# A change to a kernel

A Trainium2 kernel in raw Bass. Each change is traced through the code before it is run; then its result is given, and at the end why.

## The inputs

From the reference program:

~~~python
D_MODEL = 1024
BATCH = 1
SEQ = 4096
DEPTH = 1
CHUNK = 64
D_MIX = D_MODEL
SB_HEADS = 8
SB_HEAD_DIM = 64
SB_WIDTH = SB_HEADS * SB_HEAD_DIM
LRU_WIDTH = D_MIX - SB_WIDTH
LRU_BLOCKS = 8
LRU_BLOCK_W = LRU_WIDTH // LRU_BLOCKS
CONV_W = 4
RG_C = 8.0
Q_BLOCK = 128
N_GROUPS = 4
EXPERTS_PER_GROUP = 8
N_EXPERTS = N_GROUPS * EXPERTS_PER_GROUP
TOP_K_FINE = 2
D_EXPERT = 512
EPS = 1e-6
IN_COLS = 3 * SB_WIDTH + 2 * LRU_WIDTH
kernel_name = "hymba_stickbreak_rglru_hiermoe"
_drawn_inputs = setup_inputs
def setup_inputs(seed: int = 0) -> dict:
    key = jax.random.key(seed)
    ks = jax.random.split(key, 24)
    f32 = jnp.float32
    nrm = lambda k, shp, fan: jax.random.normal(k, shp, f32) * (fan ** -0.5)
    u_dec = jax.random.uniform(ks[10], (LRU_WIDTH,), f32, 0.9, 0.999)
    a0 = u_dec ** (1.0 / RG_C)
    lam = jnp.log(a0) - jnp.log1p(-a0)
    return {
        "x": jax.random.normal(ks[0], (BATCH, SEQ, D_MODEL), f32),
        "norm1_g": 1.0 + 0.05 * jax.random.normal(ks[1], (D_MODEL,), f32),
        "w_in": nrm(ks[2], (D_MODEL, IN_COLS), D_MODEL),
        "conv_w": nrm(ks[3], (CONV_W, LRU_WIDTH), CONV_W),
        "conv_b": 0.02 * jax.random.normal(ks[4], (LRU_WIDTH,), f32),
        "w_rgate": nrm(ks[5], (LRU_BLOCKS, LRU_BLOCK_W, LRU_BLOCK_W), LRU_BLOCK_W),
        "b_rgate": 0.02 * jax.random.normal(ks[6], (LRU_WIDTH,), f32),
        "w_igate": nrm(ks[7], (LRU_BLOCKS, LRU_BLOCK_W, LRU_BLOCK_W), LRU_BLOCK_W),
        "b_igate": 0.02 * jax.random.normal(ks[8], (LRU_WIDTH,), f32),
        "lam": lam,
        "sb_norm_g": 1.0 + 0.05 * jax.random.normal(ks[9], (SB_WIDTH,), f32),
        "lru_norm_g": 1.0 + 0.05 * jax.random.normal(ks[11], (LRU_WIDTH,), f32),
        "w_out": nrm(ks[12], (D_MIX, D_MODEL), D_MIX),
        "norm2_g": 1.0 + 0.05 * jax.random.normal(ks[13], (D_MODEL,), f32),
        "w_group": nrm(ks[14], (D_MODEL, N_GROUPS), D_MODEL),
        "b_group": 0.01 * jax.random.normal(ks[15], (N_GROUPS,), f32),
        "w_fine": nrm(ks[16], (D_MODEL, N_EXPERTS), D_MODEL),
        "b_fine": 0.01 * jax.random.normal(ks[17], (N_EXPERTS,), f32),
        "w_e_gate": nrm(ks[18], (N_EXPERTS, D_MODEL, D_EXPERT), D_MODEL),
        "w_e_up": nrm(ks[19], (N_EXPERTS, D_MODEL, D_EXPERT), D_MODEL),
        "w_e_down": nrm(ks[20], (N_EXPERTS, D_EXPERT, D_MODEL), D_EXPERT),
        "final_g": 1.0 + 0.05 * jax.random.normal(ks[21], (D_MODEL,), f32),
    }
def setup_inputs(seed=0):
    import zlib
    import numpy as np
    out = dict(_drawn_inputs(seed))
    spreads = {}
    factors = {'b_rgate': 6.326, 'b_igate': 5.089, 'b_group': 58.7, 'b_fine': 5.428}
    for name, (base, spread) in spreads.items():
        noise = np.random.default_rng([zlib.crc32(name.encode()), seed]).standard_normal(out[name].shape)
        drawn = base * np.exp(spread * noise) if base else spread * noise
        out[name] = __import__('jax').numpy.asarray(drawn.astype(out[name].dtype))
    for name, factor in factors.items():
        out[name] = (out[name] * factor).astype(out[name].dtype)
    return out
~~~

## The kernel

This version passes the check below. Parts that the changes do not touch are left out, as marked.

~~~python
from contextlib import ExitStack
import numpy as np
import concourse.bass as bass
from concourse import mybir
F32 = mybir.dt.float32
F32R = mybir.dt.float32r
BF16 = mybir.dt.bfloat16
I32 = mybir.dt.int32
U32 = mybir.dt.uint32
ALU = mybir.AluOpType
ACT = mybir.ActivationFunctionType
AX = mybir.AxisListType
P = 128
D = 1024
S = 4096
DC = D // P
GT = 512
NG = S // GT
TT = GT // P
NT = S // P
HD = 64
# ... lines 22 to 33 left out
TOPK = 2
# ... lines 35 to 41 left out
def alloc(nc, ctx):
# ... lines 43 to 51 left out
    sb = lambda name, shape, dt=F32: ctx.enter_context(nc.sbuf_tensor(name, shape, dt))
    ps = lambda name, shape, dt=F32: ctx.enter_context(nc.psum_tensor(name, shape, dt))
    return sb, ps, sem
def hold(engine, k, semaphore, value):
    engine.wait_ge(semaphore, value)
    engine.sem_inc(k.passed, 1)
def f32(ap):
    return ap.bitcast(F32)
def constants(nc, k, io):
    with ExitStack() as ctx:
        sb, ps, sem = alloc(nc, ctx)
# ... lines 63 to 65 left out
        def _(pool):
            nc.gpsimd.memset(k.ident[:], 0.0)
# ... lines 68 to 74 left out
            for m in (k.ident, k.ident_bf):
# ... lines 76 to 95 left out
        def _(dve):
            dve.wait_ge(selected, 1)
            nc.vector.tensor_copy(k.ident_r[:], k.ident[:]).then_inc(filled, 1)
            dve.wait_ge(filled, 2)
class NormedGroups:
    def __init__(self, nc, k, io, sb, ps, sem, tag, normed=False):
        self.nc, self.k, self.io, self.normed = nc, k, io, normed
        self.x = sb(tag + "x", [P, TT, D])
        self.junk = sb(tag + "junk", [P, D])
        self.sumsq = sb(tag + "sumsq", [P, TT])
        self.rms = sb(tag + "rms", [P, TT])
        self.hi = sb(tag + "u_hi", [P, DC, GT], F32R)
        self.lo = sb(tag + "u_lo", [P, DC, GT], F32R)
        self.tr = [ps(f"{tag}tr{i}", [P, GT]) for i in range(2)]
        self.x_loaded = [sem(f"{tag}x_loaded{t}") for t in range(TT)]
# ... lines 111 to 117 left out
    def load(self, sp, G):
        for t in range(TT):
            sp.dma_start(self.x[:, t, :], self.io.x[bass.ds(G * GT + t * P, P), :]).then_inc(self.x_loaded[t], 16)
    def load_after(self, sp, G):
        hold(sp, self.k, self.transposed, G * DC + DC)
        self.load(sp, G + 1)
    def norm(self, act, G):
        nc = self.nc
        for t in range(TT):
            act.wait_ge(self.x_loaded[t], G * 16 + 16)
            if t > 0:
                act.wait_ge(self.squared, G * TT + t)
            nc.scalar.activation(self.junk[:], self.x[:, t, :], ACT.Square,
                                 accum_out=self.sumsq[:, t:t + 1]).then_inc(self.squared, 1)
        act.wait_ge(self.squared, G * TT + TT)
        nc.scalar.activation(self.rms[:], self.sumsq[:], ACT.Sqrt, scale=1.0 / D,
                             bias=self.k.eps[:]).then_inc(self.rms_ready, 1)
    def scale(self, dve, G):
        nc = self.nc
        if not self.normed:
            dve.wait_ge(self.rms_ready, G + 1)
            nc.vector.reciprocal(self.k.rinv[:, bass.ds(G * TT, TT)], self.rms[:]).then_inc(self.rinv_ready, 1)
            dve.wait_ge(self.rinv_ready, G + 1)
        for t in range(TT):
            if self.normed:
                dve.wait_ge(self.x_loaded[t], G * 16 + 16)
            nc.vector.tensor_scalar(self.x[:, t, :], self.x[:, t, :], self.k.rinv[:, bass.ds(G * TT + t, 1)], None,
                                    ALU.mult).then_inc(self.x_scaled, 1)
    def transpose(self, pe, G, c):
        nc = self.nc
        if c == 0:
            pe.wait_ge(self.x_scaled, G * TT + TT)
        pe.wait_ge(self.lo_ready, G * DC + c + 1)
        for t in range(TT):
            last = nc.tensor.transpose(self.tr[c % 2][:, t * P:(t + 1) * P], self.x[:, t, c * P:(c + 1) * P],
                                       self.k.ident[:])
        last.then_inc(self.transposed, 1)
    def high(self, act, G, chunks=range(DC)):
        nc = self.nc
        for c in chunks:
            act.wait_ge(self.transposed, G * DC + c + 1)
            nc.scalar.activation(self.hi[:, c, :], self.tr[c % 2][:], ACT.Copy,
                                 scale=self.k.g_norm1[:, c:c + 1]).then_inc(self.hi_ready, 1)
    def low(self, dve, G, chunks=range(DC)):
        nc = self.nc
        for c in chunks:
            dve.wait_ge(self.hi_ready, G * DC + c + 1)
            nc.vector.scalar_tensor_tensor(self.lo[:, c, :], self.tr[c % 2][:], self.k.g_norm1[:, c:c + 1],
                                           f32(self.hi[:, c, :]), ALU.mult, ALU.subtract).then_inc(self.lo_ready, 1)
    def product(self, pe, G, bank, weights, col, chunks):
        nc = self.nc
        for c in chunks:
            pe.wait_ge(self.lo_ready, G * DC + c + 3)
            for n, (w, u) in enumerate(((weights.hi, self.hi), (weights.hi, self.lo), (weights.lo, self.hi))):
# ... lines 172 to 185 left out
class SplitWeights:
    def __init__(self, nc, src, cols, sb, sem, tag, gain=None):
        self.nc, self.src, self.gain = nc, src, gain
        self.hi = sb(tag + "w_hi", [P, DC, cols], F32R)
        self.lo = sb(tag + "w_lo", [P, DC, cols], F32R)
# ... lines 191 to 201 left out
    def high(self, act, chunks=range(DC)):
        for c in chunks:
            act.wait_ge(self.arrived[c % 2], 16 * (c // 2 + 1))
            self.nc.scalar.activation(self.hi[:, c, :], self.raw[:, c % 2, :], ACT.Copy,
                                      scale=self.factor(c)).then_inc(self.high_ready, 1)
    def low(self, dve, chunks=range(DC)):
        for c in chunks:
            dve.wait_ge(self.high_ready, c + 1)
            self.nc.vector.scalar_tensor_tensor(self.lo[:, c, :], self.raw[:, c % 2, :], self.factor(c),
# ... lines 211 to 219 left out
def qkv(nc, k, io):
    with ExitStack() as outer:
        sb, ps, sem = alloc(nc, outer)
        weights = SplitWeights(nc, io.w_in[:, 0:3 * W_SB], 3 * W_SB, sb, sem, "qkv_")
        with ExitStack() as ctx:
            sb, ps, sem = alloc(nc, ctx)
            ug = NormedGroups(nc, k, io, sb, ps, sem, "qkv_")
            out = [ps(f"qkv_out{i}", [P, GT]) for i in range(4)]
            dv_tr = [ps(f"qkv_dv_tr{i}", [P, GT]) for i in range(2)]
# ... lines 229 to 257 left out
            def _(pe):
                with pe.Fori(0, NG) as G:
# ... lines 260 to 267 left out
                    for j in range(NP):
                        pe.wait_ge(dv_ready, G * NP + j + 1)
                        pe.wait_ge(dv_staged, G * NP + j + 1)
                        for b in range(TT):
                            last = nc.tensor.transpose(dv_tr[j % 2][:, b * P:(b + 1) * P],
                                                       dv[:, j, b * P:(b + 1) * P], k.ident[:])
# ... lines 274 to 277 left out
            def split_high(act, G, m):
                act.wait_ge(qk_done, G * 8 + m + 1)
                act.wait_ge(qk_stored[m % 4], G * 64 + (m // 4) * 32 + 32)
                nc.scalar.activation(st_hi[m % 4][:], out[m % 4][:], ACT.Copy).then_inc(qk_high, 1)
            def act_group(act, G, last):
                for j in range(NP):
                    act.wait_ge(v_done, G * NP + j + 1)
                    act.wait_ge(v_carried, G * NP + j + 1)
                    nc.scalar.activation(v[:, j, 1:GT + 1], out[j][:], ACT.Copy).then_inc(v_copied, 1)
# ... lines 287 to 290 left out
                for j in range(NP):
                    act.wait_ge(dv_transposed, G * NP + j + NP + 1)
                    act.wait_ge(dv_stored[j % 2], G * 32 + (j // 2) * 16 + 16)
                    nc.scalar.activation(st_dv[j % 2][:], dv_tr[j % 2][:], ACT.Copy).then_inc(dv_staged, 1)
# ... lines 295 to 309 left out
            def dve_group(dve, G, last):
                for j in range(NP):
# ... lines 312 to 315 left out
                    nc.vector.tensor_copy(k.v_last[:, bass.ds(G * TT + j * NT, TT)], v[:, j, P::P])
# ... lines 317 to 338 left out
            def store_qk(sp, G, m):
                dst_hi, dst_lo = (io.q_hi, io.q_lo) if m < 4 else (io.k_hi, io.k_lo)
                hold(sp, k, qk_low, G * 8 + m + 5)
                rows = slice((m % 4) * P, (m % 4 + 1) * P)
                sp.dma_start(dst_hi[rows, bass.ds(G * GT, GT)], f32(st_hi[m % 4][:])).then_inc(qk_stored[m % 4], 16)
                sp.dma_start(dst_lo[rows, bass.ds(G * GT, GT)], f32(st_lo[m % 4][:])).then_inc(qk_stored[m % 4], 16)
            def sp_group(sp, G, last):
# ... lines 346 to 349 left out
                for j in range(NP):
                    hold(sp, k, dv_staged, G * NP + j + 3)
                    dst = io.dv[bass.ds(G * GT, GT), j * P:(j + 1) * P].rearrange("(b p) c -> p b c", p=P)
                    sp.dma_start(dst, st_dv[j % 2][:].rearrange("p (b c) -> p b c", b=TT)).then_inc(dv_stored[j % 2], 16)
# ... lines 354 to 370 left out
def lru(nc, k, io):
    with ExitStack() as outer:
        sb, ps, sem = alloc(nc, outer)
# ... lines 374 to 377 left out
        with ExitStack() as ctx:
            sb, ps, sem = alloc(nc, ctx)
# ... lines 380 to 382 left out
            ug = NormedGroups(nc, k, io, sb, ps, sem, "lru_", normed=True)
            out = [ps(f"lru_out{i}", [P, GT]) for i in range(4)]
            gate_out = [ps(f"lru_gate_out{i}", [P, GT]) for i in range(2)]
# ... lines 386 to 422 left out
            def sp_stores(sp, G):
                for j in range(NL):
                    hold(sp, k, out_ready, G * NL + j + NL + 1)
# ... lines 426 to 428 left out
            def _(sp):
# ... lines 430 to 433 left out
                for n, src in enumerate((io.w_rgate, io.w_igate)):
                    for half in range(2):
                        lanes = slice(64 * half, 64 * half + 64)
                        sp.dma_start(gates[lanes, n, :, 64 * half:64 * half + 64],
# ... lines 438 to 465 left out
            def act_middle(act, G):
                for j in range(NL):
                    act.wait_ge(x_done, G * NL + j + 1)
                    act.wait_ge(x_carried, G * NL + j + 1)
                    nc.scalar.activation(xl[:, j, H:], out[j][:], ACT.Copy).then_inc(x_copied, 1)
# ... lines 471 to 537 left out
                    nc.vector.tensor_tensor_scan(h[:, j, :], a[:, j, :], sq[:, j, :], state[:, j:j + 1],
                                                 ALU.mult, ALU.add).then_inc(h_ready, 1)
                for j in range(NL):
                    dve.wait_ge(h_ready, G * NL + j + NL + 1)
                    nc.vector.tensor_copy(state[:, j:j + 1], h[:, j, GT - 1:GT]).then_inc(state_ready, 1)
                    nc.vector.tensor_tensor(sq[:, j, :], h[:, j, :], gelu[:, j, :], ALU.mult).then_inc(out_ready, 1)
            def dve_slope(dve):
                count = [0]
                def link(instruction):
                    count[0] += 1
                    instruction.then_inc(step, 1)
                    dve.wait_ge(step, count[0])
                link(nc.vector.tensor_scalar(w[:], k.lam[:], -1.0, None, ALU.mult))
                link(nc.vector.tensor_tensor(relu[:], k.lam[:], w[:], ALU.max))
                dve.wait_ge(exp_ready, 1)
                link(nc.vector.tensor_scalar(w[:], e[:], 2.0, None, ALU.add))
                link(nc.vector.reciprocal(w2[:], w[:]))
                link(nc.vector.tensor_tensor(w[:], w2[:], e[:], ALU.mult))
                link(nc.vector.tensor_tensor(w2[:], w[:], w[:], ALU.mult))
                terms = 10
                link(nc.vector.memset(acc[:], 1.0 / (2 * terms + 1)))
                for n in range(terms - 1, -1, -1):
                    link(nc.vector.tensor_tensor(e[:], acc[:], w2[:], ALU.mult))
                    link(nc.vector.tensor_scalar(acc[:], e[:], 1.0 / (2 * n + 1), None, ALU.add))
                link(nc.vector.tensor_tensor(e[:], acc[:], w[:], ALU.mult))
                link(nc.vector.tensor_scalar(w[:], e[:], -2.0 * RG_C, None, ALU.mult))
                link(nc.vector.tensor_scalar(relu[:], k.lam[:], 0.0, RG_C, ALU.min, ALU.mult))
                link(nc.vector.tensor_tensor(slope[:], relu[:], w[:], ALU.add))
                link(nc.vector.tensor_scalar(neg_slope[:], slope[:], -1.0, None, ALU.mult))
                dve.sem_inc(slope_ready, 1)
            @block.vector
            def _(dve):
                dve_slope(dve)
                nc.vector.memset(xl[:], 0.0).then_inc(zeroed, 1)
                nc.vector.memset(state[:], 0.0).then_inc(zeroed, 1)
                dve.wait_ge(zeroed, 2)
                dve.sem_inc(x_carried, NL)
                dve.sem_inc(state_ready, NL)
                dve.sem_inc(ug.lo_ready, 2)
                dve.sem_inc(g_ready, NL)
                dve.sem_inc(out_ready, NL)
                dve.sem_inc(r_ready, 1)
                dve.sem_inc(i_ready, 1)
                dve.sem_inc(th_ready, NL)
                dve.sem_inc(h_ready, NL)
                dve.sem_inc(in_ready, NL)
                dve.sem_inc(ix_ready, NL)
                ug.scale(dve, 0)
                first_low(dve, weights, ug)
                dve_middle(dve, 0, False)
                with dve.Fori(1, NG - 1) as G:
                    ug.low(dve, G)
                    dve_tail(dve, G - 1)
                    dve_middle(dve, G, False)
                ug.low(dve, NG - 1)
                dve_tail(dve, NG - 2)
                dve_middle(dve, NG - 1, True)
                dve_tail(dve, NG - 1)
            @block.gpsimd
            def _(pool):
                nc.gpsimd.memset(gates[:], 0.0).then_inc(cleared, 1)
                with pool.Fori(0, NG) as G:
                    for j in range(NL):
                        pool.wait_ge(a_ready, G * NL + j + 1)
                        pool.wait_ge(stored[j], G * 16 + 16)
                        nc.gpsimd.tensor_tensor(sq[:, j, :], a[:, j, :], a[:, j, :], ALU.mult).then_inc(sq_ready, 1)
                    for j in range(NL):
                        pool.wait_ge(m_ready, G * NL + j + 1)
                        pool.wait_ge(ix_ready, G * NL + j + NL + 1)
                        nc.gpsimd.tensor_tensor(sq[:, j, :], th[:, j, :], ig[:, j, :], ALU.mult).then_inc(in_ready, 1)
def attention(nc, k, io):
    units = [(G, c) for G in range(NG - 1, -1, -1) for c in range(G, -1, -1)]
    U = len(units)
    K = 4 * U
    SCORE_LEAD, TURN_LEAD = 8, 2
    scale = HD ** -0.5
    with ExitStack() as ctx:
        sb, ps, sem = alloc(nc, ctx)
        q_hi, q_lo = sb("att_q_hi", [P, S], F32R), sb("att_q_lo", [P, S], F32R)
        k_hi, k_lo = sb("att_k_hi", [P, S], F32R), sb("att_k_lo", [P, S], F32R)
        dv = sb("att_dv", [P, NT, P])
        stay = sb("att_stay", [P, 4, 2 * GT])
        R = sb("att_R", [P, 3, 2, TT, GT])
        RT = sb("att_RT", [P, 2, 4, GT])
        stage = sb("att_stage", [P, 2, GT])
        z = [ps(f"att_z{i}", [P, 2 * GT]) for i in range(2)]
        rt = [ps(f"att_rt{i}", [P, GT]) for i in range(2)]
        out = [ps(f"att_out{i}", [P, GT]) for i in range(2)]
        chunk_loaded = [sem(f"att_chunk_loaded{g}") for g in range(NG)]
        z_done = sem("att_z_done")
        stay_ready = sem("att_stay_ready")
        scanned = sem("att_scanned")
        rt_done = [sem(f"att_rt_done{h}") for h in range(2)]
        rt_copied = [sem(f"att_rt_copied{h}") for h in range(2)]
        av_done = sem("att_av_done")
        out_copied = sem("att_out_copied")
        stored = [sem(f"att_stored{i}") for i in range(2)]
        LOADS = 5
        block = ctx.enter_context(nc.Block())
        def unit_of(step):
            G, c = units[step % K // 4]
            return G, c, step % 4
        def bank_of(G):
            return (NG - 1 - G) % 2
        def load_pair(sp, hp, g, pairs):
            cols = slice(g * GT, (g + 1) * GT)
            for dst, src in pairs:
                sp.dma_start(f32(dst[:, cols]), src[bass.ds(hp * P, P), cols]).then_inc(chunk_loaded[g], 16)
        def load_queries(sp, hp, g):
            load_pair(sp, hp, g, ((q_hi, io.q_hi), (q_lo, io.q_lo)))
        def load_keys(sp, hp, g):
            load_pair(sp, hp, g, ((k_hi, io.k_hi), (k_lo, io.k_lo)))
            cols = slice(g * GT, (g + 1) * GT)
            sp.dma_start(dv[:, g * TT:(g + 1) * TT, :],
                         io.dv[cols, bass.ds(hp * P, P)].rearrange("(t p) c -> p t c", p=P)).then_inc(chunk_loaded[g], 16)
        @block.sync
        def _(sp):
            for g in range(NG - 1, -1, -1):
                load_keys(sp, 0, g)
                load_queries(sp, 0, g)
            with sp.Fori(1, NP) as hp:
                for g in range(NG - 1, -1, -1):
                    hold(sp, k, av_done, 4 + (hp - 1) * K + 4 * (units.index((g, g)) + 1))
                    load_keys(sp, hp, g)
                    if g > 0:
                        hold(sp, k, av_done, 4 + (hp - 1) * K + 4 * (units.index((g, 0)) + 1))
                    load_queries(sp, hp, g)
        def keys_of(c, G, qt):
            return (qt + 1) * P if c == G else GT
        def query_start(c, G, s):
            return s * P if c == G else 0
        def scores(pe, hp, step):
            G, c, s = unit_of(step)
            if s == 0 and (c == G or G == NG - 1):
                pe.wait_ge(chunk_loaded[c], (hp + step // K) * 16 * LOADS + 16 * LOADS)
            for t in (step, step + 1):
                qt = t % 4
                width = keys_of(c, G, qt)
                keys, rows = slice(c * GT, c * GT + width), slice(G * GT + qt * P, G * GT + (qt + 1) * P)
                pe.wait_ge(stay_ready, hp * K + t + 1)
                for n, (a, b) in enumerate(((q_hi, k_hi), (q_lo, k_hi), (q_hi, k_lo))):
                    for h in range(2):
                        lanes = slice(h * HD, (h + 1) * HD)
                        last = nc.tensor.matmul(z[t % 2][:, h * GT:h * GT + width], a[lanes, rows], b[lanes, keys],
                                                start=(n == 0), stop=(n == 2 and c != G))
                        if n == 2 and c != G:
                            last.then_inc(z_done, 1)
            if c == G:
                for t in (step, step + 1):
                    width = keys_of(c, G, t % 4)
                    for h in range(2):
                        nc.tensor.matmul(z[t % 2][:, h * GT + width - P:h * GT + width], k.ident_bf[:], k.mask[:],
                                         start=False, stop=True).then_inc(z_done, 1)
        def transposes(pe, hp, step):
            G, c, s = unit_of(step)
            n = step // 4
# ... lines 694 to 703 stand in the diff
                pe.wait_ge(out_copied, hp * NG + (NG - 1 - G) + 1)
            for h in range(2):
                pe.wait_ge(rt_copied[h], hp * K + step + 2)
            queries = slice(query_start(c, G, s), GT)
            for h in range(2):
                last = nc.tensor.matmul(out[bank_of(G)][h * HD:(h + 1) * HD, queries], dv[:, c * TT + s, h * HD:(h + 1) * HD],
                                        RT[:, h, s, queries], start=(c == G and s == 0), stop=(c == 0 and s == 3))
            last.then_inc(av_done, 1)
        def pe_pair(pe, hp, i, end):
            if 0 <= 2 * i + TURN_LEAD < end:
                transposes(pe, hp, 2 * i + TURN_LEAD)
            if 2 * i + SCORE_LEAD < end:
                scores(pe, hp, 2 * i + SCORE_LEAD)
            if 0 <= 2 * i + TURN_LEAD < end:
                transposes(pe, hp, 2 * i + TURN_LEAD + 1)
            if i >= 0:
                for step in (2 * i, 2 * i + 1):
                    values(pe, hp, step)
        def over_heads(engine, pair):
            for i in range(-SCORE_LEAD // 2, 0):
                pair(engine, 0, i, K)
            with engine.Fori(0, NP - 1) as hp:
                for i in range(K // 2):
                    pair(engine, hp, i, 2 * K)
            for i in range(K // 2):
                pair(engine, NP - 1, i, K)
        @block.tensor
        def _(pe):
            over_heads(pe, pe_pair)
        def sigmoids(act, hp, step):
            G, c, s = unit_of(step)
            act.wait_ge(z_done, hp * 2 * K + 2 * step + 2)
            act.wait_ge(scanned, hp * 2 * K + 2 * step + 2)
            width = keys_of(c, G, s)
            pair = lambda tile: tile.rearrange("p (h n) -> p h n", h=2)[:, :, 0:width]
            done = nc.scalar.activation(pair(stay[:, step % 4, :]), pair(z[step % 2][:]), ACT.Sigmoid, scale=-scale)
            done.then_inc(stay_ready, 1)
        def turned(act, hp, step):
            G, c, s = unit_of(step)
            queries = slice(query_start(c, G, s), GT)
            for h in range(2):
                act.wait_ge(rt_done[h], 12 + hp * K + step + 1)
                if h == 0:
                    act.wait_ge(av_done, hp * K + step + 1)
                nc.scalar.activation(RT[:, h, s, queries], rt[h][:, queries], ACT.Copy).then_inc(rt_copied[h], 1)
        def results(act, hp, step):
            G, c, s = unit_of(step)
            if s != 3 or c != 0:
                return
            j = NG - 1 - G
            act.wait_ge(av_done, 4 + hp * K + step + 1)
            act.wait_ge(stored[bank_of(G)], hp * 16 * (NG // 2) + 16 * (j // 2) + 16)
            for qt in range(TT):
                cols = slice(qt * P, (qt + 1) * P)
                done = nc.scalar.activation(stage[:, bank_of(G), cols], out[bank_of(G)][:, cols], ACT.Identity,
                                            bias=k.v_last[:, bass.ds(hp * NT + G * TT + qt, 1)])
            done.then_inc(out_copied, 1)
            act.wait_ge(out_copied, 2 + hp * NG + j + 1)
            act.dma_start(io.mix_t[bass.ds(hp * P, P), G * GT:(G + 1) * GT],
                          stage[:, bank_of(G), :]).then_inc(stored[bank_of(G)], 16)
        def act_pair(act, hp, i, end):
            for half in range(2):
                if 0 <= 2 * i + TURN_LEAD < end:
                    turned(act, hp, 2 * i + TURN_LEAD + half)
                if 2 * i + SCORE_LEAD < end:
                    sigmoids(act, hp, 2 * i + SCORE_LEAD + half)
            if i >= 0:
                results(act, hp, 2 * i + 1)
        @block.scalar
        def _(act):
            for s in stored:
                act.sem_inc(s, 16)
            over_heads(act, act_pair)
            for s in stored:
                act.wait_ge(s, 16 * (NP * NG // 2 + 1))
        def scans(dve, hp, step):
            G, c, s = unit_of(step)
            n = step // 4
            dve.wait_ge(stay_ready, 2 + hp * K + step + 1)
            width = keys_of(c, G, s)
            for h in range(2):
                dve.wait_ge(rt_done[h], hp * K + 4 * n + 4)
                if c == G:
                    initial = 1.0
                else:
                    dve.wait_ge(scanned, 8 + hp * 8 * U + 8 * (n - 1) + 2 * s + h + 1)
                    initial = R[:, (n - 1) % 3, h, s, 0:1]
                src = stay[:, step % 4, h * GT:h * GT + width]
                nc.vector.tensor_tensor_scan(R[:, n % 3, h, s, 0:width][:, ::-1], src[:, ::-1], src[:, ::-1],
                                             initial, ALU.mult, ALU.bypass).then_inc(scanned, 1)
        def dve_pair(dve, hp, i, end):
            for step in (2 * i, 2 * i + 1):
                if step + SCORE_LEAD < end:
                    scans(dve, hp, step + SCORE_LEAD)
        @block.vector
        def _(dve):
            dve.sem_inc(stay_ready, 2)
            dve.sem_inc(scanned, 8)
            dve.sem_inc(av_done, 4)
            dve.sem_inc(out_copied, 2)
            for h in range(2):
                dve.sem_inc(rt_done[h], 12)
                dve.sem_inc(rt_copied[h], 1)
            over_heads(dve, dve_pair)
def mix(nc, k, io):
    with ExitStack() as outer:
        sb, ps, sem = alloc(nc, outer)
        weights = SplitWeights(nc, io.w_out, D, sb, sem, "mix_", gain=k.g_mix)
        with ExitStack() as ctx:
            sb, ps, sem = alloc(nc, ctx)
            RING = 4
            NR = NGRP + NE
            w_router = sb("mix_w_router", [P, DC, NR])
            g_norm2 = sb("mix_g_norm2", [P, D])
            raw = sb("mix_raw", [P, RING, DC, P])
            hi = sb("mix_hi", [P, RING, DC, P], F32R)
            lo = sb("mix_lo", [P, RING, DC, P], F32R)
            sq = sb("mix_sq", [P, 2, DC, P])
            sq2 = sb("mix_sq2", [P, 2, DC // 2, P])
            x = sb("mix_x", [P, RING, D])
            h = sb("mix_h", [P, RING, D])
            u2 = sb("mix_u2", [P, RING, D])
            u2_t = sb("mix_u2_t", [P, 2, DC, P])
            junk = sb("mix_junk", [P, D])
            rms, rinv = sb("mix_rms", [P, 2]), sb("mix_rinv", [P, 2])
            sum2, rms2, rinv2 = sb("mix_sum2", [P, 1]), sb("mix_rms2", [P, 1]), sb("mix_rinv2", [P, 1])
            half_out = [[ps(f"mix_out{half}{n}", [P, GT]) for n in range(2)] for half in range(2)]
            sums = ps("mix_sums", [P, 2])
            tr = [ps(f"mix_tr{i}", [P, GT]) for i in range(2)]
            logits = ps("mix_logits", [P, NR])
            params = sem("mix_params")
            raw_loaded = [sem(f"mix_raw_loaded{i}") for i in range(RING)]
            x_loaded = [sem(f"mix_x_loaded{i}") for i in range(RING)]
            hi_ready = sem("mix_hi_ready")
            sq_ready = sem("mix_sq_ready")
            lo_ready = sem("mix_lo_ready")
            sq2_ready = sem("mix_sq2_ready")
            sums_done = sem("mix_sums_done")
            rms_ready = sem("mix_rms_ready")
            rinv_ready = sem("mix_rinv_ready")
            first_done = sem("mix_first_done")
            second_done = sem("mix_second_done")
            half_ready = sem("mix_half_ready")
            h_ready = sem("mix_h_ready")
            squared = sem("mix_squared")
            rms2_ready = sem("mix_rms2_ready")
            rinv2_ready = sem("mix_rinv2_ready")
            u2_ready = sem("mix_u2_ready")
            u2_transposed = sem("mix_u2_transposed")
            u2_t_ready = sem("mix_u2_t_ready")
            logits_done = sem("mix_logits_done")
            logits_ready = sem("mix_logits_ready")
            stored = [sem(f"mix_stored{i}") for i in range(RING)]
            block = ctx.enter_context(nc.Block())
            def groups(engine, group):
                group(engine, 0, True, False)
                with engine.Fori(1, NG - 1) as G:
                    group(engine, G, False, False)
                group(engine, NG - 1, False, True)
            def load(sp, G, t):
                T = G * RING + t
                sp.dma_start(raw[:, t, :, :], io.mix_t[:, bass.ds(T * P, P)].rearrange("(c p) s -> p c s", p=P)
                             ).then_inc(raw_loaded[t], 16)
                sp.dma_start(x[:, t, :], io.x[bass.ds(T * P, P), :]).then_inc(x_loaded[t], 16)
            def sp_group(sp, G, first, last):
                for t in range(RING):
                    T = G * RING + t
                    hold(sp, k, h_ready, T * 2 + 4)
                    if not last:
                        load(sp, G + 1, t)
                    hold(sp, k, u2_ready, T + 2)
# ... lines 875 to 891 left out
            def pool_group(pool, G, first, last):
# ... lines 893 to 901 left out
            def pe_transposes(pe, T, t):
                pe.wait_ge(u2_ready, T + 2)
                pe.wait_ge(u2_t_ready, T + 1)
                for c in range(DC):
                    last = nc.tensor.transpose(tr[c // 4][:, (c % 4) * P:(c % 4 + 1) * P], u2[:, t, c * P:(c + 1) * P],
                                               k.ident[:])
# ... lines 908 to 915 left out
            def pe_group(pe, G, first, last):
                for t in range(RING):
                    T = G * RING + t
                    before = not (first and t == 0)
# ... lines 920 to 927 left out
                    for half in range(2):
                        if not before:
                            pe.wait_ge(weights.low_ready, (half + 1) * DC // 2)
                        for n in range(2):
                            pe.wait_ge((half_ready, h_ready)[half], T * 2 + n + 1)
                            for c in range(half * NP, half * NP + NP):
                                for m, (a, w) in enumerate(((hi, weights.hi), (lo, weights.hi), (hi, weights.lo))):
# ... lines 935 to 949 left out
            def act_inputs(act, G, t):
# ... lines 951 to 953 left out
                nc.scalar.activation(hi[:, t, :, :], raw[:, t, :, :], ACT.Copy).then_inc(hi_ready, 1)
                act.wait_ge(sq2_ready, T + 1)
                nc.scalar.activation(sq[:, t % 2, :, :], raw[:, t, :, :], ACT.Square).then_inc(sq_ready, 1)
            def act_u2_t(act, T, t):
                act.wait_ge(u2_transposed, T + 1)
                act.wait_ge(logits_done, T + 1)
                for i in range(2):
                    end = nc.scalar.activation(u2_t[:, t % 2, 4 * i:4 * i + 4, :], tr[i][:].rearrange("p (c n) -> p c n", c=4), ACT.Copy)
                end.then_inc(u2_t_ready, 1)
            def act_group(act, G, first, last):
                for t in range(RING):
# ... lines 965 to 972 left out
                    if not (first and t == 0):
# ... lines 974 to 987 left out
            def dve_low(dve, G, t):
                T = G * RING + t
                dve.wait_ge(hi_ready, T + 1)
                nc.vector.tensor_tensor(lo[:, t, :, :], raw[:, t, :, :], f32(hi[:, t, :, :]), ALU.subtract).then_inc(lo_ready, 1)
# ... lines 992 to 994 left out
            def dve_group(dve, G, first, last):
                for t in range(RING):
# ... lines 997 to 1003 left out
                    for n in range(2):
                        cols = slice(n * GT, (n + 1) * GT)
# ... lines 1006 to 1012 left out
                    for n in range(2):
                        cols = slice(n * GT, (n + 1) * GT)
# ... lines 1015 to 1018 left out
                    if not (first and t == 0):
# ... lines 1020 to 1037 left out
class ExpertWeights:
    def __init__(self, nc, k, io, sb, sem):
# ... lines 1040 to 1044 left out
        self.lo = sb("ew_lo", [P, MATRICES, WM], F32R)
# ... lines 1046 to 1048 left out
    def load(self, sp, e):
        for m in range(MATRICES):
            if not isinstance(e, int):
                hold(sp, self.k, self.low_ready[m], e * PIECES)
# ... lines 1053 to 1056 left out
    def high(self, act, m, e):
        act.wait_ge(self.loaded[m], e * 16 + 16)
        for i in range(PIECES):
            cols = slice(i * WM // PIECES, (i + 1) * WM // PIECES)
            self.nc.scalar.activation(self.hi[:, m, cols], self.raw[:, m, cols], ACT.Copy).then_inc(self.high_ready[m], 1)
    def low(self, engine, m, e, pieces=range(PIECES)):
        for i in pieces:
            cols = slice(i * WM // PIECES, (i + 1) * WM // PIECES)
            engine.wait_ge(self.high_ready[m], e * PIECES + i + 1)
            engine.tensor_tensor(self.lo[:, m, cols], self.raw[:, m, cols], f32(self.hi[:, m, cols]),
                                 ALU.subtract).then_inc(self.low_ready[m], 1)
    def passes(self, a_hi, a_lo, m, chunks, col):
        row = WM // self.chunks[m]
        for a, w in ((a_hi, self.hi), (a_hi, self.lo), (a_lo, self.hi)):
            for c in chunks:
                yield a, a[:, c, :], w[:, m, c * row + col:c * row + col + GT]
def route(nc, k, io):
    with ExitStack() as ctx:
        sb, ps, sem = alloc(nc, ctx)
# ... lines 1076 to 1084 left out
        top, first = [small(f"top{i}") for i in range(TOPK)], [small(f"first{i}") for i in range(TOPK)]
# ... lines 1086 to 1089 left out
        both = sb("rt_both", [P, NT * NE], BF16)
        seg = sb("rt_seg", [P, NE, NT])
        sums = sb("rt_sums", [P, 2, NE * NT])
# ... lines 1093 to 1104 left out
        prefix = [ps(f"rt_prefix{i}", [P, GT]) for i in range(2)]
        total = [ps(f"rt_total{i}", [P, GT]) for i in range(2)]
        place = ps("rt_place", [P, WIDE])
        tables = ps("rt_tables", [1, 2 * P])
# ... lines 1109 to 1111 left out
        iota_ready, step, g_exp_ready, ratio_ready = sem("rt_iota_ready"), sem("rt_step"), sem("rt_g_exp_ready"), sem("rt_ratio_ready")
# ... lines 1113 to 1144 left out
        def _(pe):
# ... lines 1146 to 1151 left out
            for turn in range(TOPK * NT // BT):
                pe.wait_ge(hot_ready, turn + 1)
                for t in range(BT):
                    last = nc.tensor.matmul(place[:], lane_hot[:, turn % 2, t, :], row_hot[:, turn % 2, t, :],
                                            start=(turn == 0 and t == 0), stop=(turn == TOPK * NT // BT - 1 and t == BT - 1))
                last.then_inc(placed, 1)
            pe.wait_ge(facts_ready, 1)
            for i in range(2):
                last = nc.tensor.matmul(tables[0:1, i * P:(i + 1) * P], tile_facts[:, i:i + 1], k.ident[:], start=True, stop=True)
            last.then_inc(tables_done, 1)
        @block.vector
        def _(dve):
# ... lines 1164 to 1186 left out
            for c in range(TOPK):
# ... lines 1188 to 1190 left out
                link(V.tensor_reduce(first[c][:], cand[:], AX.X, ALU.min))
                link(V.tensor_tensor(hot[c], cand[:], spread(first[c][:], NE), ALU.is_equal))
# ... lines 1193 to 1233 left out
            for turn in range(TOPK * NT // BT):
                c, t = divmod(turn * BT, NT)
                if turn >= 2:
                    dve.wait_ge(placed, turn - 1)
                lanes, rows = lane_hot[:, turn % 2, :, :], row_hot[:, turn % 2, :, :]
                wide = lambda ap, n: ap.unsqueeze(2).to_broadcast([P, BT, n])
                numbers = lambda n: iota[:, 0:n].unsqueeze(1).to_broadcast([P, BT, n])
                link(V.tensor_tensor(lanes, wide(lane_f[:, c, t:t + BT], P), numbers(P), ALU.is_equal))
# ... lines 1242 to 1257 left out
def experts(nc, k, io):
    with ExitStack() as ctx:
        sb, ps, sem = alloc(nc, ctx)
# ... lines 1261 to 1268 left out
        gate, up = ps("ex_gate", [P, DE]), ps("ex_up", [P, DE])
        h_tr = [ps(f"ex_h_tr{i}", [P, GT])[:, 0:2 * P] for i in range(2)]
        x_tr = [ps(f"ex_x_tr{i}", [P, GT]) for i in range(2)]
        down = [ps(f"ex_down{i}", [P, GT]) for i in range(2)]
# ... lines 1273 to 1299 left out
        def _(pool):
# ... lines 1301 to 1306 left out
            with pool.Fori(0, tiles(pool)) as T:
                pool.wait_ge(x_transposed[1], T + 1)
                nc.gpsimd.tensor_copy(index[:], k.ids[:, bass.ds(T + 1, 1)]).then_inc(index_ready, 1)
                hold(pool, k, index_ready, T + 2)
                gather()
        def transpose_x(pe, half):
            for c in range(4):
                last = nc.tensor.transpose(x_tr[half][:, c * P:(c + 1) * P],
                                           xg[:, (4 * half + c) * P:(4 * half + c + 1) * P], k.ident[:])
            last.then_inc(x_transposed[half], 1)
        @block.tensor
        def _(pe):
# ... lines 1319 to 1321 left out
            with pe.Fori(0, tiles(pe)) as T:
# ... lines 1323 to 1335 left out
                for half in range(2):
                    pe.wait_ge(hidden_ready[half], T + 2)
                    for f in range(2 * half, 2 * half + 2):
                        last = nc.tensor.transpose(h_tr[half][:, (f % 2) * P:(f % 2 + 1) * P], hidden[:, f * P:(f + 1) * P],
                                                   k.ident[:])
# ... lines 1341 to 1351 left out
        def x_high(act, T, half):
            nc.scalar.activation(x_hi[:, 4 * half:4 * half + 4, :], x_tr[half][:].rearrange("p (c n) -> p c n", c=4),
                                 ACT.Copy).then_inc(x_hi_ready[half], 1)
        def x_low(dve, half):
            chunks = slice(4 * half, 4 * half + 4)
# ... lines 1357 to 1359 left out
        def _(act):
# ... lines 1361 to 1364 left out
            with act.Fori(0, tiles(act)) as T:
# ... lines 1366 to 1373 left out
                for half in range(2):
                    act.wait_ge(h_transposed[half], T + 2)
                    nc.scalar.activation(h_hi[:, 2 * half:2 * half + 2, :], h_tr[half].rearrange("p (f n) -> p f n", f=2),
                                         ACT.Copy).then_inc(h_hi_ready[half], 1)
# ... lines 1378 to 1385 left out
                nc.scalar.activation(y[:, 0:GT], down[0][:], ACT.Copy).then_inc(y_ready[0], 1)
# ... lines 1387 to 1392 left out
            hold(act, k, y_stored, n * 16 + 16)
        @block.vector
        def _(dve):
# ... lines 1396 to 1403 left out
            with dve.Fori(0, tiles(dve)) as T:
# ... lines 1405 to 1410 left out
                for half in range(2):
                    cols = slice(half * DE // 2, (half + 1) * DE // 2)
# ... lines 1413 to 1430 left out
def routed_experts(nc, k, io):
    with ExitStack() as ctx:
        sb, ps, sem = alloc(nc, ctx)
# ... lines 1434 to 1436 left out
def combine(nc, k, io):
    with ExitStack() as ctx:
        sb, ps, sem = alloc(nc, ctx)
        RING = 4
# ... lines 1441 to 1464 left out
        def sp_group(sp, G, first, last):
            for t in range(RING):
                T = G * RING + t
                hold(sp, k, sum_ready, T * 2 + 2)
                if not last:
                    load(sp, G + 1, t)
                hold(sp, k, out_ready, T + 2)
# ... lines 1472 to 1482 left out
        def pool_group(pool, G, first, last):
            for t in range(RING):
                T = G * RING + t
                if not first:
# ... lines 1487 to 1489 left out
                hold(pool, k, index_ready, T * 2 + 2)
# ... lines 1491 to 1496 left out
        def act_group(act, G, first, last):
# ... lines 1498 to 1509 left out
        def dve_group(dve, G, first, last):
# ... lines 1511 to 1534 left out
def build(nc, io):
# ... lines 1536 to 1543 left out
    with ExitStack() as ctx:
        sb, ps, sem = alloc(nc, ctx)
# ... lines 1546 to 1550 left out
        k.ident, k.ident_r, k.ident_bf = sb("ident", [P, P]), sb("ident_r", [P, P], F32R), sb("ident_bf", [P, P], BF16)
        k.before, k.ones_bf, k.ones = sb("before", [P, P], BF16), sb("ones_bf", [P, P], BF16), sb("ones", [P, 1])
# ... lines 1553 to 1591 left out
~~~

## The check

Each version is built for the chip and then run in the instruction-level simulator with its race detector on. The run must end, and the outputs must be finite and agree with the reference within bounds. A version can fail by a data race, a semaphore race, a deadlock, NaN or inf, wrong values, a read of memory that it has not written, or a refusal by the build. The simulator fills memory that was never written with NaN and refuses most reads of bytes that still belong to an earlier tile.

## Change 1, to the kernel above

~~~diff
--- before.py
+++ after.py
@@ -694,10 +694,16 @@
             for h in range(2):
                 pe.wait_ge(scanned, 8 + hp * 8 * U + 8 * n + 7 + h)
                 pe.wait_ge(rt_copied[h], hp * K + step + 1)
-                for qt in range(query_start(c, G, s) // P, TT):
-                    last = nc.tensor.transpose(rt[h][:, qt * P:(qt + 1) * P], R[:, n % 3, h, qt, s * P:(s + 1) * P],
-                                               k.ident[:])
-                last.then_inc(rt_done[h], 1)
+            first = query_start(c, G, s) // P
+            for qt in range(first, TT):
+                for turn in range(2):
+                    for h in range(2):
+                        lo = HD * (turn ^ h)
+                        lanes = slice(lo, lo + HD)
+                        last = nc.tensor.transpose(rt[h][:, qt * P + lo:qt * P + lo + HD],
+                                                   R[lanes, n % 3, h, qt, s * P:(s + 1) * P], k.ident[lanes, lanes])
+                        if qt == TT - 1 and turn == 1:
+                            last.then_inc(rt_done[h], 1)
         def values(pe, hp, step):
             G, c, s = unit_of(step)
             if c == G and s == 0:
~~~

### Trace

**Step 1. The diff.** One hunk, in `transposes` of `attention`, TensorE only.
- The four waits (`scanned`, `rt_copied[h]`, for h = 0 and 1) are kept, but all of them now come before the first transpose.
- Each 128×128 transpose becomes two transposes of `R[lanes, ...]` (64 partitions × 128 columns) with `k.ident[lanes, lanes]`, into 64 columns of `rt[h]`.
- The issue order becomes qt, turn, h, with `lo = HD * (turn ^ h)`.
- `rt_done[h]` is incremented at `qt == TT - 1 and turn == 1`.
- Touched: SBUF `R` and `k.ident`; PSUM `rt[0]` and `rt[1]`; semaphores `scanned`, `rt_copied`, `rt_done`. Nothing is allocated.

**Step 2. Shapes and operands.** HD = 64, P = 128.
- The input `R[lanes, n % 3, h, qt, s*P:(s+1)*P]` is [64, 128], so its transpose is [128, 64].
- The output `rt[h][:, qt*P + lo : qt*P + lo + HD]` is [128, 64] and matches.
- `k.ident[lanes, lanes]` is a diagonal block of the identity, hence a 64×64 identity.
- Both SBUF operands start at partition `lo`, which is 0 or 64, and the output starts at PSUM partition 0. The Trainium skill, "TensorE: Matmul & The Clock Gate", says the row of the tile position comes from where the operands start in SBUF and the column from where the output starts in PSUM, at 0/32/64/96. Tiles (0, 0) and (64, 0) satisfy that.
- All three operands are fp32. The largest column is 3·128 + 64 + 64 = 512, the edge of the tile.

**Step 3. Values.** Is every element still written at its old place? Before, `rt[h][key, qt*128 + q] = R[q, ..., key]` for q in 0..127. Now q = lo + j lands in column `qt*128 + lo + j`, the same column. For h = 0 the turns give lo = 0, 64. For h = 1 they give lo = 64, 0. Both halves are covered for each head. `first` equals the old loop start, so `turned` reads `rt[h][:, queries]` over the same written columns. On the diagonal with s = 2, qt runs 2..3, and `scans` wrote `R[..., qt, 0:width]` with width 384 and 512, which includes keys 256..383. The arithmetic is unchanged.

**Step 4. Counts on `rt_done`.** `first` is at most 3 (diagonal, s = 3), so qt = 3 always occurs and each head gets exactly one increment per step. `units` has 36 entries and K = 144. For hp = 0, `turned` waits for 12 + step + 1: 13 at step 0, 83 at step 70, 156 at step 143. The seed of 12 plus one increment per step gives those numbers. The increment sits on the last transpose issued into `rt[h]`. The same TensorE page says matmuls start and end in program order, so a single increment on the last one covers the earlier ones.

**Step 5. Can the hoisted waits deadlock?** The transposes of h = 0 now also wait for `rt_copied[1] >= step + 1` and `scanned >= 8 + 8n + 8`.
- `rt_copied[1]` is seeded with 1, so step 0 passes at once. At step t it needs `turned(t - 1)` for h = 1. That needs `rt_done[1]` of step t − 1, which is earlier on TensorE, and on its h = 0 half `av_done >= t`.
- With the seed of 4, that means `values(t - 5)`. At t = 2i + 3 this is `values(2i - 2)`, issued in pair i − 1. At t = 2i + 2 it is `values(2i - 3)`, earlier still.
- ScalarE order in pair i: turned(2i+2), sigmoids(2i+8), turned(2i+3), sigmoids(2i+9). `transposes(2i+3)` needs turned(2i+2), which comes first in the pair. `transposes(2i+2)` needs turned(2i+1), which stands behind sigmoids(2i+6), whose scores TensorE issued in pair i − 1.
- `scanned >= 8n + 16` is the scan of step 4n + 3, h = 1. `transposes(4n)` is in pair 2n − 1, and the scores and sigmoid of step 4n + 3 are in pair 2n − 3. The scan waits for `rt_done[h] >= 4n + 4`, which means transposes up to step 4n − 9.

Every wait points backwards, so no cycle forms.

**Step 6. Cross-engine order on `rt` and `R`.** ScalarE's copy of step t − 1 out of both banks is complete before any write of step t, by the two `rt_copied` waits. The copy of h = 0 at step t may overlap only the last transpose, which goes to `rt[1]`, a different bank. `scans` overwrites `R[:, n % 3]` after both `rt_done[h]` waits, each placed before its head's scan, and these cover all of TensorE's reads of unit n − 3.

**Step 7. TensorE neighbours in one bank.** `rt[h]` is [128, 512] fp32, 2048 bytes, which is one bank if aligned. The tiles allocated before it, z[0] and z[1], are 4096 bytes each. Issue order for step 0 (G = 7, c = 7, s = 0):

| # | qt | turn | h | row tile | bank | columns |
|---|---|---|---|---|---|---|
| 1 | 0 | 0 | 0 | 0 | rt[0] | 0:64 |
| 2 | 0 | 0 | 1 | 64 | rt[1] | 64:128 |
| 3 | 0 | 1 | 0 | 64 | rt[0] | 64:128 |
| 4 | 0 | 1 | 1 | 0 | rt[1] | 0:64 |
| 5 | 1 | 0 | 0 | 0 | rt[0] | 128:192 |

Do two different row tiles write one bank with nothing between them? Instruction 1 (rows 0–63) and instruction 3 (rows 64–127) both write `rt[0]`, on all 128 partitions and so in all four quadrants. Instructions 2 and 4 do the same to `rt[1]`. The loop holds no wait, and no increment before qt = 3.

The Trainium skill, "PSUM — Partial Sum Buffer", says different row tiles cannot access one bank at the same time and that software must synchronise them. It also reports a measured collision error for two such writes.

**Step 8. Does the interleave order them?** Instruction 3 shares its row tile with instruction 2, so it could at most be held until 2 leaves those rows. That 3 then cannot overlap 1 is a timing argument through a neighbour. The TensorE page gives program order for starts and for ends separately, with different row tiles starting about 4 ns apart. It does not state that a later start follows an earlier end. No semaphore joins 1 to 3, or 3 to 5.

The pattern in `scores` differs. There h picks both `lanes` and the bank (`z[...][:, h * GT:...]`), so each half-height row tile keeps to its own bank. In the change, each bank alternates row tiles every second instruction. That is the new hazard, and it occurs in every call of `transposes`.

**Step 9. Weighing.** Shapes, values, semaphore counts and cross-engine order all close (steps 2–6). One fault stays open: writes from row tiles 0 and 64 into the same bank of `rt[h]`, with only queue order between them. It is first met at instructions 1 and 3 of `transposes(pe, 0, 0)`. The `turn ^ h` pattern keeps directly adjacent instructions in different banks, so a detector that compares only neighbours, or that credits the chain through instruction 2, would let it pass. A build refusal of the 64-partition transpose is a smaller possibility. The forecast is a PSUM bank conflict reported as a data race, with a pass as the close alternative.

Verdict before the run: it fails with a data race (chance of passing: 42 in 100).

### Result

The version failed with a data race.

~~~text
PsumBankConflict: PSUM bank conflict (core 0): PE WRITE(att_rt0) and the earlier PE WRITE(att_rt0) both use PSUM bank 4, partitions 0-31, and nothing orders them: the earlier instruction is PE instruction #4589 and engine PE is only synchronized with PE instructions through #4576. PSUM collision: two Tensor Engine matmuls from different row tiles (stationary operands at SBUF partitions 0 and 64, tiling mode 64x128) write the same PSUM bank quadrant (partitions 0-127 and 0-127) without ordering. The PE array runs different row tiles of one tiling mode concurrently; on trn2 this is NRT error 1004 (PSUM_COLLISION) at 4 or more fp32 columns per matmul and silently wrong sums at 1-2 columns.
Prior Instruction I-3238 :  PE Matmult wait:S[att_rt_copied1]>=1 out=[dt.float32@att_rt0_set:[[512, 128], [1, 64]]] in=[dt.float32@ident_set:[[128, 64], [1, 64]], dt.float32@att_R_set:[[12288, 64], [1, 128]]] start_tensor_calc=True stop_tensor_calc=True is_transpose=True tile_size=(64, 128) tile_position=(0, 0) 
Current Instruction I-3240 :  PE Matmult out=[dt.float32@att_rt0_set+64:[[512, 128], [1, 64]]] in=[dt.float32@ident_set+8256:[[128, 64], [1, 64]], dt.float32@att_R_set+786432:[[12288, 64], [1, 128]]] start_tensor_calc=True stop_tensor_calc=True is_transpose=True tile_size=(64, 128) tile_position=(64, 0) 
~~~

## Trying a fix

Step 7 found this: its instructions 1 and 3 are I-3238 at tile position (0, 0) and I-3240 at (64, 0), both writing `att_rt0`, bank 4. PE is synchronized only through #4576, before #4589. A completion wait or an explicit drain must separate each bank's two row tiles.

~~~diff
--- before.py
+++ after.py
@@ -631,4 +631,5 @@
         rt_copied = [sem(f"att_rt_copied{h}") for h in range(2)]
         av_done = sem("att_av_done")
+        half_turned = sem("att_half_turned")
         out_copied = sem("att_out_copied")
         stored = [sem(f"att_stored{i}") for i in range(2)]
@@ -696,6 +697,8 @@
                 pe.wait_ge(rt_copied[h], hp * K + step + 1)
             first = query_start(c, G, s) // P
-            for qt in range(first, TT):
-                for turn in range(2):
+            for turn in range(2):
+                if turn == 1:
+                    pe.wait_ge(half_turned, hp * 2 * K + 2 * step + 2)
+                for qt in range(first, TT):
                     for h in range(2):
                         lo = HD * (turn ^ h)
@@ -703,6 +706,6 @@
                         last = nc.tensor.transpose(rt[h][:, qt * P + lo:qt * P + lo + HD],
                                                    R[lanes, n % 3, h, qt, s * P:(s + 1) * P], k.ident[lanes, lanes])
-                        if qt == TT - 1 and turn == 1:
-                            last.then_inc(rt_done[h], 1)
+                        if qt == TT - 1:
+                            last.then_inc(rt_done[h] if turn == 1 else half_turned, 1)
         def values(pe, hp, step):
             G, c, s = unit_of(step)
~~~

With `turn` outermost, each bank keeps one row tile per turn, and `half_turned` orders the swap. Each step adds two increments and waits for `hp * 2 * K + 2 * step + 2`, so step 0 needs 2. Both increments precede the wait on TensorE, so no cycle arises; the next step remains behind `rt_copied`. Each `rt_done[h]` still rises once, on its last transpose. The remaining risks are the extra semaphore and a fault hidden behind the first; both look small. Chance of passing: 88 in 100.

The patched version passed the check.

The pass confirms the order and the counts in the simulator; the patched version was not run on a chip. The patch cures the fault: within a turn each bank takes one row tile, and `half_turned` stands between the turns. As both increments are awaited, the first transpose of turn 1 into `rt[0]` also waits for turn 0's last write to `rt[1]`.

## Why change 1 failed

The deciding rule comes from the message and from the Trainium skill, "PSUM — Partial Sum Buffer", which agree: different row tiles of one tiling mode may not write one bank quadrant unordered, even at disjoint columns. The original transposes used all 128 partitions, so there was no second row tile to collide with.

By that page a chip is at risk too, if the two writes overlap in time (error 1004 at 4 or more columns; these write 64); not run.

The trace in hindsight. Steps 7 and 8 decided it: the first names the two writes, and the second rightly refused to credit the interleave.

Step 5 holds on recount in "The scan waits for `rt_done[h] >= 4n + 4`, which means transposes up to step 4n − 9": with the seed of 12, 4n − 8 increments are needed, steps 0 to 4n − 9.

The first run settles both doubts of step 9: the build accepted the 64-partition transposes, and the detector looks past direct neighbours. Step 7's "one bank if aligned" rested on unseen allocation; the message's bank 4 fits two z tiles of two banks each. The patched version keeps the hoisted waits that step 5 examined, and it passed with them.

To carry over. When TensorE transposes or matmuls use several row tiles, list row tile, PSUM bank and output quadrants for each instruction in issue order. Within one tiling mode, each bank quadrant must be written by one row tile only, or a wait on the earlier tile's completion or an explicit drain must stand between the tiles; alternating banks between neighbours orders nothing.
